# A change to a kernel

A Trainium2 kernel in Tile. Each change is traced through the code before it is run; then its result is given, and at the end why.

## The inputs

From the reference program:

~~~python
D_MODEL = 1024
BATCH = 1
SEQ = 512
DEPTH = 2
GRID_W = 64
BLOCK = 128
N_MEM = 256
EPS = 1e-6
ROPE_THETA = 10000.0
NEG_INF = -1e30
F32 = jnp.float32
A_HEADS = 4
A_DK = 64
A_DV = 2 * A_DK
B_HEADS = 8
B_Q_LORA = 256
B_KV_LORA = 128
B_NOPE = 64
B_ROPE = 32
B_DV = 64
C_HEADS = 8
C_KV_HEADS = 2
C_DH = 64
WINDOW = 128
D_HEADS = 8
D_KV_HEADS = 2
D_DH = 64
X_HEADS = 4
X_DH = 128
D_FF = 4 * D_MODEL
REL_BUCKETS = 32
REL_MAX_DIST = 128
N_BRANCH = 4
BRANCH_W = 512
IN_SIZES = (
    A_HEADS * 2 * A_DK,
    A_HEADS * 2 * A_DK,
    A_HEADS * A_DV,
    B_Q_LORA,
    B_KV_LORA,
    B_ROPE,
    C_HEADS * C_DH,
    C_KV_HEADS * C_DH,
    C_KV_HEADS * C_DH,
    D_HEADS * D_DH,
    D_KV_HEADS * D_DH,
    D_KV_HEADS * D_DH,
    N_BRANCH * D_MODEL,
)
IN_WIDTH = 7584
kernel_name = "hybrid_gated_parallel_encoder"
_drawn_inputs = setup_inputs
def setup_inputs(seed: int = 0) -> dict:
    key = jax.random.key(seed)
    ks = iter(jax.random.split(key, 40))
    L = DEPTH
    def w(shape, fan_in):
        return jax.random.normal(next(ks), shape, F32) * fan_in ** -0.5
    def gain(shape):
        return 1.0 + 0.02 * jax.random.normal(next(ks), shape, F32)
    def small(shape, sc):
        return sc * jax.random.normal(next(ks), shape, F32)
    return {
        "x": jax.random.normal(next(ks), (BATCH, SEQ, D_MODEL), F32),
        "mem": jax.random.normal(next(ks), (BATCH, N_MEM, D_MODEL), F32),
        "rel_bias": small((REL_BUCKETS, A_HEADS + C_HEADS), 0.1),
        "g_mix": gain((L, D_MODEL)),
        "w_in": w((L, D_MODEL, IN_WIDTH), D_MODEL),
        "lam": small((L, 4, A_DK), 0.1),
        "g_qk_a": gain((L, 2, A_DK)),
        "g_sub_a": gain((L, A_DV)),
        "g_cq": gain((L, B_Q_LORA)),
        "g_ckv": gain((L, B_KV_LORA)),
        "w_uq": w((L, B_Q_LORA, B_HEADS * (B_NOPE + B_ROPE)), B_Q_LORA),
        "w_ukv": w((L, B_KV_LORA, B_HEADS * (B_NOPE + B_DV)), B_KV_LORA),
        "g_qk_b": gain((L, 2, B_NOPE + B_ROPE)),
        "g_qk_c": gain((L, 2, C_DH)),
        "sink_c": small((L, C_HEADS), 0.5),
        "g_qk_d": gain((L, 2, D_DH)),
        "w_branch": w((L, N_BRANCH, BRANCH_W, D_MODEL), BRANCH_W),
        "w_out": w((L, D_MODEL, D_MODEL), D_MODEL),
        "g_x": gain((L, D_MODEL)),
        "g_mem": gain((L, D_MODEL)),
        "w_xq": w((L, D_MODEL, X_HEADS * X_DH), D_MODEL),
        "w_xkv": w((L, D_MODEL, 2 * X_HEADS * X_DH), D_MODEL),
        "g_qk_x": gain((L, 2, X_DH)),
        "w_xo": w((L, X_HEADS * X_DH, D_MODEL), X_HEADS * X_DH),
        "g_mlp": gain((L, D_MODEL)),
        "w_up": w((L, D_MODEL, D_FF), D_MODEL),
        "w_down": w((L, D_FF, D_MODEL), D_FF),
    }
def setup_inputs(seed=0):
    import zlib
    import numpy as np
    out = dict(_drawn_inputs(seed))
    spreads = {}
    factors = {'g_mix': 3.204,
     'g_qk_a': 4.329,
     'g_sub_a': 5.448,
     'g_cq': 8.0,
     'g_ckv': 8.0,
     'g_qk_b': 8.0,
     'g_qk_c': 8.0,
     'sink_c': 8.0,
     'g_qk_d': 8.0,
     'g_x': 8.0,
     'g_mem': 8.0,
     'g_qk_x': 8.0}
    for name, (base, spread) in spreads.items():
        noise = np.random.default_rng([zlib.crc32(name.encode()), seed]).standard_normal(out[name].shape)
        drawn = base * np.exp(spread * noise) if base else spread * noise
        out[name] = __import__('jax').numpy.asarray(drawn.astype(out[name].dtype))
    for name, factor in factors.items():
        out[name] = (out[name] * factor).astype(out[name].dtype)
    return out
~~~

## The kernel

This version passes the check below. Parts that the changes do not touch are left out, as marked.

~~~python
import math
from contextlib import ExitStack
import numpy as np
import concourse.bass as bass
import concourse.tile as tile
from concourse import mybir
from concourse._compat import with_exitstack
F32 = mybir.dt.float32
F32R = mybir.dt.float32r
AF = mybir.ActivationFunctionType
ALU = mybir.AluOpType
AX = mybir.AxisListType
P = 128
S = 512
D = 1024
KD = D // P
L = 2
NM = 256
EPS = 1e-6
NTB = S // P
NEG = -1e30
GATE0 = 3488
ROWS = [("aq", 64), ("ak", 64), ("cq", 64), ("ck", 64), ("dq", 64), ("dk", 64), ("bq", 96), ("bk", 96),
        ("xq", 128), ("xk", 128), ("sub", 128), ("sink", 8), ("lam", 256)]
ROW_OFF = {}
NROW = 0
# ... lines 27 to 29 left out
FEATS = [("mix", 8), ("x", 8), ("mem", 8), ("mlp", 8), ("cq", 2), ("ckv", 1)]
FEAT_OFF = {}
NFEAT = 0
# ... lines 33 to 35 left out
def _unit_widths():
    u = [("B", 0, 416)]
    u += [("A", h, 384) for h in range(4)]
    u += [("C", g, 384) for g in range(2)]
    u += [("D", g, 384) for g in range(2)]
    return u
def _plan():
    off, pos = {}, 0
    def add(key, n):
        nonlocal pos
        off[key] = (pos, n)
        pos += n * P
# ... lines 48 to 71 left out
PLAN, NWTS = _plan()
FILL = "g_gggggg|_gg|_gg|_gggggggg|g_bb|bb_bbbbg__gg|gg_bbbbbbbgb_gg_gbgbbbbgbgbb_k"
# ... lines 74 to 90 left out
):
    nc = tc.nc
    PS = bass.MemoryType.PSUM
    V, A, G, T, SY = nc.vector, nc.scalar, nc.gpsimd, nc.tensor, nc.sync
    cp = ctx.enter_context(tc.tile_pool(name="cp", bufs=1))
    sp = ctx.enter_context(tc.tile_pool(name="sp", bufs=1))
    pp = ctx.enter_context(tc.tile_pool(name="pp", bufs=1, space=PS))
    dp = ctx.enter_context(tc.tile_pool(name="dp", bufs=1, space=bass.MemoryType.DRAM))
    BUFS = dict(s=14, T=8, wst=3, whi=4, wlo=4, tok=4, spl=2, v=2, bias=2, p=5, z=2, zr=1, zg=2, yl=2, of=1, pt=3, st=24,
                sf=8)
    PB = dict(dn=2, sc=2, tr=2, pv=1, df=1)
    cnt = [0]
    def tl(tag, shape, dt=F32):
        cnt[0] += 1
        return sp.tile(shape, dt, tag=tag, name=f"{tag}{cnt[0]}", bufs=BUFS[tag])
    def slot(dt=F32R, tag="s"):
        return tl(tag, [P, 2, S], dt)
    def tslot():
        return slot(tag="T")
    def ptile():
        return tl("p", [P, S + 2])
    def ztile():
        return tl("z", [P, S])
    def stat(n):
        return tl("st", [P, 8])[:, :n]
    def fstat(n):
        return tl("sf", [P, 16])[:, :n]
    def psum(tag, dt=F32):
        cnt[0] += 1
        return pp.tile([P, S], dt, tag=tag, name=f"{tag}{cnt[0]}", bufs=PB[tag])
    def const(name, shape, dt=F32):
        return cp.tile(shape, dt, tag=name, name=name)
    def f(ap):
        return ap.bitcast(F32)
    def bc(ap, axis, n):
        a = ap.unsqueeze(axis)
        shp = list(a.shape)
        shp[axis] = n
        return a.to_broadcast(shp)
    rot = {"ev": 0, "big": 0}
    def sub_lo(dst, src, hi, eng=None):
        (eng or V).tensor_tensor(out=dst, in0=src, in1=f(hi), op=ALU.subtract)
    def evac(dst, src):
        rot["ev"] += 1
        if rot["ev"] % 2:
            A.copy(dst, src)
        else:
            V.tensor_copy(dst, src)
    def mm3(ps, lh, ll, rh, rl, first, last):
        a = T.matmul(ps, lhsT=lh, rhs=rh, start=first, stop=False)
        T.matmul(ps, lhsT=lh, rhs=rl, start=False, stop=False)
        b = T.matmul(ps, lhsT=ll, rhs=rh, start=False, stop=last)
        return a, b
    tails = {}
    def chain(key, first, last=None):
        if key in tails:
            tc.add_manual_dep(first.ins, tails[key].name,
                              mybir.DependencyInfo(mybir.DependencyClass.NoSync, mybir.DependencyReason.DATA), reason=key)
        tails[key] = (last or first).ins
    def big():
        rot["big"] += 1
        return ("dn", "dn", "df")[(rot["big"] - 1) % 3]
# ... lines 153 to 156 left out
    idf, jf = f(idr), f(jr)
    ones = const("ones", [P, P])
    V.memset(ones, 1.0)
    mhalf = const("mhalf", [P, 32])
# ... lines 161 to 174 left out
    dt_ = const("ropd_t", [P, 2, NTB, 64])
    kr_raw = const("kr_raw", [P, NTB, 32])
    kr_hl = const("kr_hl", [P, NTB, 2, 32], F32R)
    def fcol(l, name, i):
        o, _ = FEAT_OFF[name]
        return ftile[:, l, o + i:o + i + 1]
    tscr = dp.tile([12, 1024], F32, tag="tscr", name="tscr")
    def load_tables():
        for t, src_ in ((idr, ident), (jr, jrev)):
            t0 = ztile()[:, :P]
            SY.dma_start(t0, src_)
            V.tensor_copy(t, t0)
        SY.dma_start(bt_, ropb)
        SY.dma_start(dt_, ropd)
    def bias_table():
        oh = tl("spl", [P, 1024])
        SY.dma_start(oh[:32, :1023], onehot)
        rb = tl("tok", [P, 12])
        SY.dma_start(rb[:32, :], rel)
        cm = tl("spl", [P, 1024])
        SY.dma_start(cm[:12, :1023], cmask)
        for c0, c1 in ((0, 512), (512, 1023)):
            ps = psum("dn")
            T.matmul(ps[:12, :c1 - c0], lhsT=rb[:32, :], rhs=oh[:32, c0:c1], start=True, stop=True)
            V.tensor_tensor(out=cm[:12, c0:c1], in0=ps[:12, :c1 - c0], in1=cm[:12, c0:c1], op=ALU.add)
        SY.dma_start(tscr[:, :1023], cm[:12, :1023])
    def bias_tile(h, w0, n):
        t = tl("bias", [P, 896])
        a = tscr[h, :]
        SY.dma_start(t[:, :n], bass.AP(tensor=a.tensor, offset=a.offset + w0, ap=[[1, P], [1, n]]))
        return t
    def layer_tables(l):
# ... lines 207 to 211 left out
        def r(name):
            o, w = ROW_OFF[name]
            return r0[:, o:o + w] if o < cut else r1[:, o - cut:o - cut + w]
        V.scalar_tensor_tensor(out=ga, in0=r("aq"), scalar=8.0, in1=r("ak"), op0=ALU.mult, op1=ALU.mult)
        V.scalar_tensor_tensor(out=gc, in0=r("cq"), scalar=8.0, in1=r("ck"), op0=ALU.mult, op1=ALU.mult)
        V.scalar_tensor_tensor(out=gbn, in0=r("bq")[:, :64], scalar=64.0 / math.sqrt(96.0), in1=r("bk")[:, :64],
                               op0=ALU.mult, op1=ALU.mult)
        V.scalar_tensor_tensor(out=gx, in0=r("xq"), scalar=math.sqrt(128.0), in1=r("xk"), op0=ALU.mult, op1=ALU.mult)
        V.tensor_scalar(gs, r("sub"), math.sqrt(128.0) * (1.0 - lam_init), None, op0=ALU.mult)
        V.tensor_scalar(nsink, r("sink"), -1.0, None, op0=ALU.mult)
        lm = r("lam").rearrange("p (a b d) -> p a b d", a=2, b=2)
        lp = ptile()
        lpv = lp[:, :128].rearrange("p (a d) -> p a d", a=2)
        V.tensor_tensor(out=lpv, in0=lm[:, :, 0, :], in1=lm[:, :, 1, :], op=ALU.mult)
        ls = stat(4)
        V.tensor_reduce(out=ls[:, 0:2], in_=lpv, axis=AX.X, op=ALU.add)
        G.tensor_tensor(out=ls[:, 2:4], in0=econ, in1=ls[:, 0:2], op=ALU.pow)
        V.tensor_tensor(out=nlam, in0=ls[:, 3:4], in1=ls[:, 2:3], op=ALU.subtract)
        V.tensor_scalar(nlam, nlam, -lam_init, None, op0=ALU.add)
        V.tensor_copy(gqr, r("bq")[:, 64:96])
        V.tensor_scalar(gkr, r("bk")[:, 64:96], 32.0 / math.sqrt(96.0), None, op0=ALU.mult)
        V.tensor_copy(gd[:, 0:4, :], bc(r("dq"), 1, 4))
        V.tensor_scalar(gd[:, 4, :], r("dk"), 8.0, None, op0=ALU.mult)
    def wload(key, tag="wst"):
        off, n = PLAN[key]
        st = tl(tag, [P, 1024])
        i = SY.dma_start(st[:, :n], bass.AP(tensor=wts.tensor, offset=wts.offset + off, ap=[[n, P], [1, n]]))
        chain("w", i)
        hi = tl("whi", [P, 1024], F32R)
        lo = tl("wlo", [P, 1024], F32R)
        chain("wh", A.copy(hi[:, :n], st[:, :n]))
        step = n // 4 if n % 4 == 0 else n // 2
        for c in range(0, n, step):
            sub_lo(lo[:, c:c + step], st[:, c:c + step], hi[:, c:c + step], G)
        return hi[:, :n], lo[:, :n]
    def wview(w, k):
        return [x.rearrange("p (k c) -> p k c", k=k) for x in w]
    def rpow(dst, src, add, n):
        G.tensor_scalar(dst, src, add, None, op0=ALU.add)
        G.tensor_tensor(out=dst, in0=dst, in1=mhalf[:, :n], op=ALU.pow)
    class Norm:
        def __init__(self, l, gname):
            self.l, self.g = l, gname
            self.xg = [None] * KD
            self.ss = None
            self.r = self.R = self.R2 = None
        def add(self, m, x, c0=0):
            g = fcol(self.l, self.g, m)
            c = slice(c0, c0 + x.shape[1])
            if self.xg[m] is None:
                self.xg[m] = slot()
            t = self.xg[m]
            A.activation(t[:, 0, c], x, AF.Copy, scale=g)
            V.scalar_tensor_tensor(out=t[:, 1, c], in0=x, scalar=g, in1=f(t[:, 0, c]), op0=ALU.mult, op1=ALU.subtract)
            if self.ss is None:
                self.ss = tl("of", [P, S])
            if m == 0:
                A.activation(self.ss[:, c], x, AF.Square)
            else:
                q = ptile()[:, c]
                A.activation(q, x, AF.Square)
                V.tensor_tensor(out=self.ss[:, c], in0=self.ss[:, c], in1=q, op=ALU.add)
        def add_first(self, m, x):
# ... lines 275 to 278 left out
            else:
                A.activation(t[:, 0, :], x, AF.Copy, scale=g)
            V.scalar_tensor_tensor(out=t[:, 1, :], in0=x, scalar=g, in1=f(t[:, 0, :]), op0=ALU.mult, op1=ALU.subtract)
            if m < 2:
                q = tl("of", [P, S]) if m == 0 else tl("z", [P, S])
# ... lines 284 to 312 left out
    Rrow = const("Rrow", [P, S])
    def tok_proj(norm, views, width, evacf, half=None, tbs=range(NTB), tags=("dn",) * 4):
        for tb in tbs:
            ps = psum(tags[tb])
            for k in range(KD):
                hi, lo = views[k // 2]
                t = norm.xg[k]
                sl = slice(tb * P, (tb + 1) * P)
                mm3(ps[:, :width], t[:, 0, sl], t[:, 1, sl], hi[:, k % 2, :], lo[:, k % 2, :], k == 0, k == KD - 1)
            evacf(tb, ps)
        for j in range(2 if half else 0):
            half(j)
    def trans(dst, srcs, idn, rows_=P, tag="dn"):
        ps = psum(tag, F32R)
        for i, s in enumerate(srcs):
            T.transpose(ps[:rows_, i * P:(i + 1) * P], s, idn)
        evac(dst, ps[:rows_, :len(srcs) * P])
    def evac_sq(tk, ps, n, groups, ss, scale):
        if scale is None:
            A.copy(tk, ps[:, :n])
            A.activation(ps[:, :n], ps[:, :n], AF.Square)
        else:
            A.activation(tk, ps[:, :n], AF.Copy, scale=scale)
            A.activation(ps[:, :n], ps[:, :n], AF.Square, scale=scale)
        for c0, nh, d, o in groups:
            V.tensor_reduce(out=ss[:, o:o + nh], in_=ps[:, c0:c0 + nh * d].rearrange("p (h d) -> p h d", h=nh), axis=AX.X,
                            op=ALU.add)
    def split_v(hi, lo, ps, scale):
        if scale is None:
            A.copy(hi, ps)
            V.tensor_tensor(out=lo, in0=ps, in1=f(hi), op=ALU.subtract)
        else:
            A.activation(hi, ps, AF.Copy, scale=scale)
            src, h = ps, f(hi)
            if len(lo.shape) > len(hi.shape):
                src, h = bc(src, 1, 2), bc(h, 1, 2)
            V.scalar_tensor_tensor(out=lo, in0=src, scalar=scale, in1=h, op0=ALU.mult, op1=ALU.subtract)
    def front_A(l, norm, h):
        views = [wview(wload((l, "A", h, c)), k=2) for c in range(4)]
        vt = tl("v", [P, NTB, 2, P], F32R)
        Tq = tslot()
        Tk = [tslot(), tslot()]
        toks = {}
        st = {}
        def ev(tb, ps):
            j, t = divmod(tb, 2)
            if t == 0:
                toks[j] = tl("tok", [P, 2, 320])
                st[j] = fstat(8)
            r = norm.r[:, tb:tb + 1]
            split_v(vt[:, tb, 0, :], vt[:, tb, 1, :], ps[:, 256:384], r)
            evac_sq(toks[j][:, t, :256], ps, 256, [(0, 4, 64, 4 * t)], st[j], r)
        def half(j):
            tk, s = toks[j], st[j]
            rpow(s, s, 64 * EPS, 8)
            qk = tk[:, :, :256].rearrange("p t (h d) -> p t h d", h=4)
            qq, kk = qk[:, :, 0:2, :], qk[:, :, 2:4, :]
            V.tensor_tensor(out=qk, in0=qk, in1=bc(s.rearrange("p (t h) -> p t h", t=2), 3, 64), op=ALU.mult)
            for m in range(2):
                V.tensor_tensor(out=kk[:, :, m], in0=kk[:, :, m], in1=bc(ga, 1, 2), op=ALU.mult)
            sq_ = tl("spl", [P, 2, 2, 2, 64], F32R)
            sk = tl("spl", [P, 2, 2, 2, 2, 64], F32R)
            A.copy(sq_[:, :, :, 0, :], qq)
            sub_lo(sq_[:, :, :, 1, :], qq, sq_[:, :, :, 0, :])
            for m in range(2):
                kd = bc(kk[:, :, m], 2, 2)
                A.copy(sk[:, m, 0], kd)
                sub_lo(sk[:, m, 1], kd, sk[:, m, 0])
            c = slice(j * 256, j * 256 + 256)
            trans(Tq[:, :, c], [sq_[:, t, m].rearrange("p a d -> p (a d)") for m in range(2) for t in range(2)], jr)
            for m in range(2):
                trans(Tk[m][:, :, c],
                      [sk[:, m, hl, t].rearrange("p a d -> p (a d)") for hl in range(2) for t in range(2)], idr)
        tok_proj(norm, views, 384, ev, half)
        return dict(Tq=Tq, Tk=Tk, v=vt)
    def p_transpose(src, nkb, idn, dsts):
        ps = psum("tr")
        for kb in range(nkb):
            T.transpose(ps[:, kb * P:(kb + 1) * P], src[:, kb * P:(kb + 1) * P], idn)
        hi, lo = dsts
        pv = ps[:, :nkb * P].rearrange("p (k q) -> p k q", k=nkb)
        A.copy(hi, pv)
        V.tensor_tensor(out=lo, in0=pv, in1=f(hi), op=ALU.subtract)
    def attn_A(l, u, h, oslots):
        Tq, Tk, vt = u["Tq"], u["Tk"], u["v"]
        bt = bias_tile(h, 0, 896)
        o32 = tl("of", [P, S]).rearrange("p (b d) -> p b d", b=NTB)
        for pr in range(2):
            pv = psum("pv").rearrange("p (a c) -> p a c", a=2)
            for qi in range(2):
                qb = 2 * pr + qi
                nm, sm = stat(2), stat(4)
                es = []
                for m in range(2):
# ... lines 407 to 427 left out
                V.scalar_tensor_tensor(out=o32[:, qb], in0=pv[:, qi, :P], scalar=sm[:, 2:3], in1=rt, op0=ALU.mult,
                                       op1=ALU.add)
        sq = ptile()[:, :S].rearrange("p (b d) -> p b d", b=NTB)
        A.activation(sq, o32, AF.Square)
        s = stat(4)
        V.tensor_reduce(out=s, in_=sq, axis=AX.X, op=ALU.add)
        rpow(s, s, 128 * EPS, 4)
        for qb in range(NTB):
            V.scalar_tensor_tensor(out=o32[:, qb], in0=o32[:, qb], scalar=s[:, qb:qb + 1], in1=gs, op0=ALU.mult,
                                   op1=ALU.mult)
        ps = psum("tr")
        for qb in range(NTB):
            T.transpose(ps[:, qb * P:(qb + 1) * P], o32[:, qb], jf)
        o = slot()
        A.copy(o[:, 0, :], ps)
        V.tensor_tensor(out=o[:, 1, :], in0=ps, in1=f(o[:, 0, :]), op=ALU.subtract)
        oslots.append(o)
    def front_G(l, norm, br, g):
        views = [wview(wload((l, br, g, c)), k=2) for c in range(4)]
        vt = tl("v", [P, NTB, 3, 64], F32R)
        Tq = [tslot(), tslot()]
        Tk = tslot()
        toks, st = {}, {}
        def ev(tb, ps):
            j, t = divmod(tb, 2)
            if t == 0:
                toks[j] = tl("tok", [P, 2, 320])
                st[j] = fstat(10)
            r = norm.r[:, tb:tb + 1]
            split_v(vt[:, tb, 1, :], vt[:, tb, 0::2, :], ps[:, 320:384], r)
            evac_sq(toks[j][:, t, :], ps, 320, [(0, 5, 64, 5 * t)], st[j], r)
        def half(j):
            tk, s = toks[j], st[j]
            rpow(s, s, 64 * EPS, 10)
            qk = tk[:, :, :320].rearrange("p t (h d) -> p t h d", h=5)
            V.tensor_tensor(out=qk, in0=qk, in1=bc(s.rearrange("p (t h) -> p t h", t=2), 3, 64), op=ALU.mult)
            kk = qk[:, :, 4, :]
            if br == "C":
                V.tensor_tensor(out=kk, in0=kk, in1=bc(gc, 1, 2), op=ALU.mult)
            else:
                V.tensor_tensor(out=qk, in0=qk, in1=bc(gd, 1, 2), op=ALU.mult)
                rope(qk[:, :, 0:4], dt_, j, 4, 2)
                rope(qk[:, :, 4:5], dt_, j, 1, 2)
            sq_ = tl("spl", [P, 2, 4, 2, 64], F32R)
            sk = tl("spl", [P, 2, 2, 2, 64], F32R)
            A.copy(sq_[:, :, :, 0, :], qk[:, :, 0:4, :])
            sub_lo(sq_[:, :, :, 1, :], qk[:, :, 0:4, :], sq_[:, :, :, 0, :])
            A.copy(sk[:, :, 0], bc(kk, 2, 2))
            sub_lo(sk[:, :, 1], bc(kk, 2, 2), sk[:, :, 0])
            c = slice(j * 256, j * 256 + 256)
            idn = jr if br == "C" else idr
            for p in range(2):
                trans(Tq[p][:, :, c],
                      [sq_[:, t, 2 * p + i].rearrange("p a d -> p (a d)") for i in range(2) for t in range(2)], idn)
            trans(Tk[:, :, c], [sk[:, t, hl].rearrange("p a d -> p (a d)") for hl in range(2) for t in range(2)], idr)
        tok_proj(norm, views, 384, ev, half)
        return dict(Tq=Tq, Tk=Tk, v=vt)
    def rope(x, tab, j, nh, nax):
        w = nax * 32
        b2 = slice(2 * j, 2 * j + 2)
        tmp = tl("zr", [P, S])[:, :2 * nh * w].rearrange("p (t h d) -> p t h d", t=2, h=nh)
        for ax in range(nax):
            for hf in range(2):
                o, oo = 32 * ax + 16 * hf, 32 * ax + 16 - 16 * hf
                V.tensor_tensor(out=tmp[:, :, :, o:o + 16], in0=x[:, :, :, oo:oo + 16],
                                in1=bc(tab[:, 1, b2, o:o + 16], 2, nh), op=ALU.mult)
        V.tensor_tensor(out=x, in0=x, in1=bc(tab[:, 0, b2, :], 2, nh), op=ALU.mult)
        V.tensor_tensor(out=x, in0=x, in1=tmp, op=ALU.add)
    def head_pair_out(pv, of, par):
        own = slice(64 * par, 64 * par + 64)
        oth = slice(64 - 64 * par, 128 - 64 * par)
        t = ztile()
        A.copy(t[own, :], pv[oth, :])
        V.tensor_tensor(out=of[own, :], in0=pv[own, :], in1=t[own, :], op=ALU.add)
    def split_o(of, oslots):
        o = slot()
        A.copy(o[:, 0, :], of)
        sub_lo(o[:, 1, :], of, o[:, 0, :])
        oslots.append(o)
    def attn_G(l, u, br, g, oslots):
        Tq, Tk, vt = u["Tq"], u["Tk"], u["v"]
        win = br == "C"
        nkb = 3 if win else 4
        nk = nkb * P
        of = None
        for j in range(4):
# ... lines 514 to 517 left out
            bt = bias_tile(4 + hh, P, 640) if win else None
            pv = psum("pv")
            for pr in range(2):
                kb0 = pr if win else 0
                pth = tl("pt", [P, 4, 256], F32R)
# ... lines 523 to 553 left out
            if par == 1:
                split_o(of, oslots)
    def front_B0(l, norm, pre):
        views = [wview(w, k=2) for w in pre + [wload((l, "B", 0, c)) for c in range(len(pre), 4)]]
        cT = [slot(), slot(), slot()]
        toks = []
        def ev(tb, ps):
            tk = tl("tok", [P, 416])
            s = fstat(3)
            toks.append((tk, s))
            evac_sq(tk, ps, 416, [(0, 1, 256, 0), (256, 1, 128, 1), (384, 1, 32, 2)], s, norm.r[:, tb:tb + 1])
        tok_proj(norm, views, 416, ev, tags=("dn", "dn", "sc", "sc"))
        for tb in range(NTB):
# ... lines 567 to 578 left out
            for i in range(3):
                g = fcol(l, "cq", i) if i < 2 else fcol(l, "ckv", 0)
                c = slice(tb * P, (tb + 1) * P)
                split_v(cT[i][:, 0, c], cT[i][:, 1, c], ps2[:, i * P:(i + 1) * P], g)
            if tb % 2:
                b2 = slice(tb - 1, tb + 1)
                kr = kr_raw[:, b2, :]
                rope(kr.unsqueeze(2), bt_, tb // 2, 1, 1)
                A.copy(kr_hl[:, b2, 0, :], kr)
                sub_lo(kr_hl[:, b2, 1, :], kr, kr_hl[:, b2, 0, :])
        return cT
    def front_B(l, cT, p):
        hi, lo = wload((l, "uqkv", p))
        uq = [x[:, :384].rearrange("p (k c) -> p k c", k=2) for x in (hi, lo)]
        ukv = [x[:, 384:640] for x in (hi, lo)]
        vt = tl("v", [P, NTB, 4, 64], F32R)
        Tq = [tslot(), tslot()]
        Tk = [tslot(), tslot()]
        toks = []
        for tb in range(NTB):
            t = tb % 2
            ps = psum("dn")
            sl = slice(tb * P, (tb + 1) * P)
            for k in range(2):
                mm3(ps[:, :192], cT[k][:, 0, sl], cT[k][:, 1, sl], uq[0][:, k, :], uq[1][:, k, :], k == 0, k == 1)
            mm3(ps[:, 192:448], cT[2][:, 0, sl], cT[2][:, 1, sl], ukv[0], ukv[1], True, True)
            if t == 0:
                toks.append((tl("tok", [P, 2, 320]), fstat(12)))
            tk, s = toks[-1]
            split_v(vt[:, tb, 0::3, :], vt[:, tb, 1:3, :], ps[:, 320:448].rearrange("p (h d) -> p h d", h=2), None)
            evac_sq(tk[:, t, :], ps, 320, [(64, 4, 64, 6 * t), (0, 2, 32, 6 * t + 4)], s, None)
        for j in range(2):
            tk, s = toks[j]
            s3 = s.rearrange("p (t c) -> p t c", t=2)
            G.tensor_scalar(s3[:, :, 0:4], s3[:, :, 0:4], 64 * EPS, None, op0=ALU.add)
            G.tensor_scalar(s3[:, :, 4:6], s3[:, :, 4:6], 32 * EPS, None, op0=ALU.add)
            G.tensor_tensor(out=s, in0=s, in1=mhalf[:, :12], op=ALU.pow)
            qr = tk[:, :, 0:64].rearrange("p t (h d) -> p t h d", h=2)
            qk = tk[:, :, 64:320].rearrange("p t (h d) -> p t h d", h=4)
            qn, kn = qk[:, :, 0:2], qk[:, :, 2:4]
            V.tensor_tensor(out=qk, in0=qk, in1=bc(s3[:, :, 0:4], 3, 64), op=ALU.mult)
            V.tensor_tensor(out=qr, in0=qr, in1=bc(s3[:, :, 4:6], 3, 32), op=ALU.mult)
            for h in range(2):
                V.tensor_tensor(out=kn[:, :, h], in0=kn[:, :, h], in1=bc(gbn, 1, 2), op=ALU.mult)
            for t_ in range(2):
                V.tensor_tensor(out=qr[:, t_], in0=qr[:, t_], in1=bc(gqr, 1, 2), op=ALU.mult)
            rope(qr, bt_, j, 2, 1)
            sq_ = tl("spl", [P, 2, 2, 2, 96], F32R)
            sk = tl("spl", [P, 2, 2, 2, 96], F32R)
            A.copy(sq_[:, 0, :, :, 0:64], qn)
            A.copy(sq_[:, 0, :, :, 64:96], qr)
            A.copy(sk[:, 0, :, :, 0:64], kn)
            sub_lo(sq_[:, 1, :, :, 0:64], qn, sq_[:, 0, :, :, 0:64])
            sub_lo(sq_[:, 1, :, :, 64:96], qr, sq_[:, 0, :, :, 64:96])
            sub_lo(sk[:, 1, :, :, 0:64], kn, sk[:, 0, :, :, 0:64])
            for hl in range(2):
                G.tensor_copy(sk[:, hl, :, :, 64:96], f(bc(kr_hl[:, 2 * j:2 * j + 2, hl, :], 2, 2)))
            c = slice(j * 256, j * 256 + 256)
            for h in range(2):
                trans(Tq[h][:96, :, c], [sq_[:, hl, tt, h, :] for hl in range(2) for tt in range(2)], idr, 96)
                trans(Tk[h][:96, :, c], [sk[:, hl, tt, h, :] for hl in range(2) for tt in range(2)], idr, 96)
        return dict(Tq=Tq, Tk=Tk, v=vt)
    def attn_B(l, u, p, oslots):
        of = tl("of", [P, S])
        for h in range(2):
            Tq, Tk = u["Tq"][h], u["Tk"][h]
            pv = psum("pv")
            for pr in range(2):
                pth = tl("pt", [P, 4, 256], F32R)
                ptl = tl("pt", [P, 4, 256], F32R)
                for qi in range(2):
                    qb = 2 * pr + qi
                    sl = slice(qb * P, qb * P + P)
                    ps = psum("sc")
                    mm3(ps, Tq[:96, 0, sl], Tq[:96, 1, sl], Tk[:96, 0, :], Tk[:96, 1, :], True, True)
                    e = ptile()[:, :S]
                    st = stat(4)
                    V.tensor_reduce(out=st[:, 0:1], in_=ps, axis=AX.X, op=ALU.max, negate=True)
                    A.activation(e, ps, AF.Exp, bias=st[:, 0:1], accum_out=st[:, 1:2])
                    V.reciprocal(st[:, 2:3], st[:, 1:2])
                    V.tensor_scalar(e, e, st[:, 2:3], None, op0=ALU.mult)
# ... lines 660 to 667 left out
        split_o(of, oslots)
    def gate_piece(l, norm, bi, m):
        b = "ABCD".index(order[bi])
        gh, gl = wview(wload((l, "gate", b, m)), k=8)
        ps = psum("df")
        for k in range(KD):
            t = norm.xg[k]
            i = mm3(ps, gh[:, k, :], gl[:, k, :], t[:, 0, :], t[:, 1, :], k == 0, k == KD - 1)
            chain("fill", *i)
        z = tl("zg", [P, S])
        V.tensor_tensor(out=z, in0=ps, in1=norm.R, op=ALU.mult)
        A.activation(z, z, AF.Tanh, scale=0.5)
        SY.dma_start(yz[bi][m, :, 1, :], z)
    def branch_piece(l, bi, o, m, state):
# ... lines 682 to 692 left out
        ps2 = psum(big() if bi == 3 else "df")
        cs = slice((m % 2) * P, (m % 2) * P + P)
        for k in range(4):
            i = mm3(ps2, bh[:, k, cs], bl[:, k, cs], o[k][:, 0, :], o[k][:, 1, :], k == 0, k == 3)
            if bi < 3:
                chain("fill", *i)
        V.scalar_tensor_tensor(out=z, in0=z, scalar=1.0, in1=ps2, op0=ALU.add, op1=ALU.mult)
# ... lines 700 to 705 left out
        A.activation(h[:, 0, :], z, AF.Copy, scale=0.5)
        V.scalar_tensor_tensor(out=h[:, 1, :], in0=z, scalar=0.5, in1=f(h[:, 0, :]), op0=ALU.mult, op1=ALU.subtract)
        state["yh"][m] = h
    def mem_prep(l):
        mg = []
        acc = tl("tok", [P, NM]) if l == 0 else None
        for c in range(2):
            st = tl("wst", [P, 4, NM])
            SY.dma_start(st, memT[c * 512:(c + 1) * 512, :].rearrange("(k p) t -> p k t", p=P))
            for k in range(4):
                if k % 2 == 0:
                    t = slot().rearrange("p a (b t) -> p a b t", b=2)
                mem_split(l, t[:, k % 2], st[:, k, :], 4 * c + k)
                mg.append(t[:, k % 2])
                if l > 0:
                    continue
                if c == 0 and k == 0:
                    A.activation(acc, st[:, k, :], AF.Square)
                else:
                    q = tl("zr", [P, S])[:, :NM]
                    A.activation(q, st[:, k, :], AF.Square)
                    G.tensor_tensor(out=acc, in0=acc, in1=q, op=ALU.add)
        if l == 0:
            ps = psum("dn")
            for tb in range(2):
                T.matmul(ps[:, tb:tb + 1], lhsT=acc[:, tb * P:(tb + 1) * P], rhs=ones[:, 0:1], start=True, stop=True)
            V.tensor_scalar(rmem, ps[:, :2], 1.0 / D, EPS, op0=ALU.mult, op1=ALU.add)
            G.tensor_tensor(out=rmem, in0=rmem, in1=mhalf[:, :2], op=ALU.pow)
        return mg
    def mem_proj(mg, views):
        pss = [psum("dn") for _ in range(2)]
        for k in range(KD):
            hi, lo = views[k // 2]
            for tb in range(2):
                sl = slice(tb * P, (tb + 1) * P)
                mm3(pss[tb], mg[k][:, 0, sl], mg[k][:, 1, sl], hi[:, k % 2, :], lo[:, k % 2, :], k == 0, k == KD - 1)
        return pss
    def mem_k(l, mg):
        KT = [tslot().rearrange("p a (b t) -> p (a b) t", b=2) for _ in range(2)]
        views = [wview(wload((l, "xk", c)), k=2) for c in range(4)]
        pss = mem_proj(mg, views)
        for tb in range(2):
            ps = pss[tb]
            sl = slice(tb * P, (tb + 1) * P)
            sp_ = xnorm_split(ps, rmem[:, tb:tb + 1], gx)
            for hl in range(2):
                trans(KT[hl][:, :, sl], [sp_[:, hl, h * P:(h + 1) * P] for h in range(4)], idr, tag="tr")
        return KT
    def mem_v(l, mg):
        VX = [tslot() for _ in range(2)]
        pss = mem_proj(mg, [wview(wload((l, "xv", c)), k=2) for c in range(4)])
        for tb in range(2):
            rm = rmem[:, tb:tb + 1]
            A.activation(VX[0][:, tb, :], pss[tb], AF.Copy, scale=rm)
            V.scalar_tensor_tensor(out=VX[1][:, tb, :], in0=pss[tb], scalar=rm, in1=f(VX[0][:, tb, :]), op0=ALU.mult,
                                   op1=ALU.subtract)
        return VX
    def mem_split(l, t, st, k):
        g = fcol(l, "mem", k)
        A.activation(t[:, 0, :], st, AF.Copy, scale=g)
        V.scalar_tensor_tensor(out=t[:, 1, :], in0=st, scalar=g, in1=f(t[:, 0, :]), op0=ALU.mult, op1=ALU.subtract)
    def xnorm_split(ps, r, gain):
        tk = tl("tok", [P, S])
        s = fstat(4)
        evac_sq(tk, ps, S, [(0, 4, 128, 0)], s, r)
        rpow(s, s, 128 * EPS, 4)
        t3 = tk.rearrange("p (h d) -> p h d", h=4)
        V.tensor_tensor(out=t3, in0=t3, in1=bc(s, 2, P), op=ALU.mult)
        if gain is not None:
            V.tensor_tensor(out=t3, in0=t3, in1=bc(gain, 1, 4), op=ALU.mult)
        sp_ = tl("spl", [P, 2, S], F32R)
        A.copy(sp_[:, 0, :], tk)
        sub_lo(sp_[:, 1, :], tk, sp_[:, 0, :])
        return sp_
    def xattn(l, norm, KT, VX, X, nm):
        views = [wview(wload((l, "xq", c)), k=2) for c in range(4)]
        xo = [slot() for _ in range(4)]
        sps, Tqs = [], []
        def ev(tb, ps):
            sps.append(xnorm_split(ps, norm.r[:, tb:tb + 1], None))
        def proj(pr):
            tok_proj(norm, views, S, ev, tbs=(2 * pr, 2 * pr + 1))
        def q_trans(pr):
            for tb in (2 * pr, 2 * pr + 1):
                Tq = slot(tag="Tv"[pr])
                for hl in range(2):
                    trans(Tq[:, hl, :], [sps[tb][:, hl, h * P:(h + 1) * P] for h in range(4)], idr, tag="tr")
                Tqs.append(Tq)
        def attend(pr):
            for hp in range(2):
                if hp == 1 and pr == 0:
                    q_trans(1)
                pth = tl("pt", [P, 2, 2, 256], F32R)
                ptl = tl("pt", [P, 2, 2, 256], F32R)
                for qi in range(2):
                    Tq = Tqs[2 * pr + qi]
                    ps = psum("sc").rearrange("p (h k) -> p h k", h=2)
                    for i in range(2):
                        h = 2 * hp + i
                        hs = slice(h * P, (h + 1) * P)
                        mm3(ps[:, i], Tq[:, 0, hs], Tq[:, 1, hs], KT[0][:, h, :], KT[1][:, h, :], True, True)
                    st = stat(6)
                    V.tensor_reduce(out=st[:, 0:2], in_=ps, axis=AX.X, op=ALU.max, negate=True)
                    e = ptile()[:, :S].rearrange("p (h k) -> p h k", h=2)
                    for i in range(2):
                        A.activation(e[:, i], ps[:, i], AF.Exp, bias=st[:, i:i + 1], accum_out=st[:, 2 + i:3 + i])
                    V.reciprocal(st[:, 4:6], st[:, 2:4])
                    V.tensor_tensor(out=e, in0=e, in1=bc(st[:, 4:6], 2, NM), op=ALU.mult)
                    qs = slice(qi * P, qi * P + P)
                    pt = psum("tr")
                    for i in range(2):
                        for kb in range(2):
                            T.transpose(pt[:, (2 * i + kb) * P:(2 * i + kb + 1) * P], e[:, i, kb * P:(kb + 1) * P], idf)
                    pv_ = pt.rearrange("p (k q) -> p k q", k=4)
                    hi = pth[:, :, :, qs].rearrange("p h k q -> p (h k) q")
                    lo = ptl[:, :, :, qs].rearrange("p h k q -> p (h k) q")
                    A.copy(hi, pv_)
                    V.tensor_tensor(out=lo, in0=pv_, in1=f(hi), op=ALU.subtract)
                po = psum("pv").rearrange("p (h q) -> p h q", h=2)
                for i in range(2):
                    h = 2 * hp + i
                    for kb in range(2):
                        hs = slice(h * P, (h + 1) * P)
                        mm3(po[:, i], VX[0][:, kb, hs], VX[1][:, kb, hs], pth[:, i, kb, :], ptl[:, i, kb, :], kb == 0,
                            kb == 1)
                for i in range(2):
                    h = 2 * hp + i
                    ds_ = slice(pr * 256, pr * 256 + 256)
                    A.copy(xo[h][:, 0, ds_], po[:, i])
                    V.tensor_tensor(out=xo[h][:, 1, ds_], in0=po[:, i], in1=f(xo[h][:, 0, ds_]), op=ALU.subtract)
        w = []
        def out_proj(pr):
            if not w:
                w.extend(wview(wload((l, "xo", c)), k=4) for c in range(4))
            c = slice(pr * 256, pr * 256 + 256)
            for m in range(8):
                wh, wl = w[m // 2]
                cs = slice((m % 2) * P, (m % 2) * P + P)
                ps = psum(big())
                for k in range(4):
                    mm3(ps[:, :256], wh[:, k, cs], wl[:, k, cs], xo[k][:, 0, c], xo[k][:, 1, c], k == 0, k == 3)
                xv = X[m // 2][:, m % 2, c]
                V.tensor_tensor(out=xv, in0=xv, in1=ps[:, :256], op=ALU.add)
                nm.add(m, xv, 256 * pr)
        proj(0)
        proj(1)
        q_trans(0)
        attend(0)
        attend(1)
        out_proj(0)
        out_proj(1)
    order = ["B", "A", "C", "D"]
    yz = [dp.tile([KD, P, 2, S], F32, tag=f"yz{i}", name=f"yz{i}") for i in range(4)]
    YTAG = ["pt", "pt", "pt", "v", "v", "s", "s", "s"]
    xscr = dp.tile([D, S], F32, tag="xscr", name="xscr")
    X = [slot(F32) for _ in range(4)]
    norm = Norm(0, "mix")
    pre = []
    for m in range(KD):
        SY.dma_start(X[m // 2][:, m % 2, :], xT[m * P:(m + 1) * P, :])
        if m % 2 == 0:
            c = m // 2
            pre.append(wload((0, "B", 0, c), "wst" if c < 2 else "pt"))
    for m in range(KD):
        norm.add_first(m, X[m // 2][:, m % 2, :])
    for l in range(L):
        if l == 0:
            load_tables()
        norm.finish(want_row=True)
        layer_tables(l)
        src = xT
        if l > 0:
            src = xscr
            for i in range(4):
                SY.dma_start(xscr[i * 256:(i + 1) * 256, :].rearrange("(a p) t -> p a t", p=P), X[i])
# ... lines 881 to 884 left out
        def front(b, i):
            if b == "B":
                return front_B(l, cT, i)
            if b == "A":
                return front_A(l, norm, i)
            return front_G(l, norm, b, i)
        def attn(b, i, u):
            if b == "B":
                attn_B(l, u, i, oall[b])
            elif b == "A":
                attn_A(l, u, i, oall[b])
            else:
                attn_G(l, u, b, i, oall[b])
        gates = [(gate_piece, l, norm, bi, m) for bi in range(4) for m in range(8)]
        brs = [[(branch_piece, l, bi, oall[order[bi]], m, state) for m in range(8)] for bi in range(4)]
        def kvfill():
            state["kt"] = mem_k(l, state["mg"])
            state["vx"] = mem_v(l, state["mg"])
# ... lines 903 to 927 left out
        X = [None] * 4
        def out_done(m, ps):
            if m % 2 == 0:
                X[m // 2] = slot(F32)
                SY.dma_start(X[m // 2], src[m * P:(m + 2) * P, :].rearrange("(a p) t -> p a t", p=P))
            xv = X[m // 2][:, m % 2, :]
            V.tensor_tensor(out=xv, in0=xv, in1=ps, op=ALU.add)
            nx.add(m, xv)
        def out_w(c):
            return wview(wload((l, "out", c)), k=2)
# ... lines 938 to 962 left out
        G.tensor_tensor(out=R2, in0=nm_.R, in1=nm_.R, op=ALU.mult)
# ... lines 964 to 1002 left out
        norm = nn
def _pack(inputs):
    parts = []
    def kt(w):
        k = w.shape[0] // P
        return w.reshape(k, P, w.shape[1]).transpose(1, 0, 2)
    def add(a):
        parts.append(np.ascontiguousarray(a).reshape(-1))
# ... lines 1011 to 1070 left out
    def tab(angs):
        c = np.concatenate([np.cos(a) for a in angs for _ in range(2)], axis=1)
        sn = np.concatenate([sg * np.sin(a) for a in angs for sg in (-1.0, 1.0)], axis=1)
        return np.ascontiguousarray(np.stack([lay(c), lay(sn)], axis=1))
# ... lines 1075 to 1099 left out
def kernel(**inputs):
# ... lines 1101 to 1104 left out
    for name, a in _arrays(inputs).items():
        arrays[f"in_{name}_dram"] = a
        args.append(nc.dram_tensor(f"in_{name}_dram", a.shape, mybir.dt.from_np(a.dtype), kind="ExternalInput").ap())
    args.append(nc.dram_tensor("out_0_dram", (D, S), F32, kind="ExternalOutput").ap())
# ... lines 1109 to 1113 left out
~~~

## The check

Each version is built for the chip and then run in the instruction-level simulator with its race detector on. The run must end, and the outputs must be finite and agree with the reference within bounds. A version can fail by a data race, a semaphore race, a deadlock, NaN or inf, wrong values, a read of memory that it has not written, or a refusal by the build. The simulator fills memory that was never written with NaN and refuses most reads of bytes that still belong to an earlier tile. Tile gives a tile its slot at its first write; tiles of one tag take their slots in the order in which the code first writes them, while other ready work may be reordered; a deadlock over slots is found when the kernel is built.

## Change 1, to the kernel above

~~~diff
--- before.py
+++ after.py
@@ -783,56 +783,53 @@
         sps, Tqs = [], []
         def ev(tb, ps):
             sps.append(xnorm_split(ps, norm.r[:, tb:tb + 1], None))
-        def proj(pr):
-            tok_proj(norm, views, S, ev, tbs=(2 * pr, 2 * pr + 1))
+        def proj(*tbs):
+            tok_proj(norm, views, S, ev, tbs=tbs, tags=("dn", "dn", "df", "pv"))
         def q_trans(pr):
             for tb in (2 * pr, 2 * pr + 1):
                 Tq = slot(tag="Tv"[pr])
                 for hl in range(2):
                     trans(Tq[:, hl, :], [sps[tb][:, hl, h * P:(h + 1) * P] for h in range(4)], idr, tag="tr")
                 Tqs.append(Tq)
-        def attend(pr):
-            for hp in range(2):
-                if hp == 1 and pr == 0:
-                    q_trans(1)
-                pth = tl("pt", [P, 2, 2, 256], F32R)
-                ptl = tl("pt", [P, 2, 2, 256], F32R)
-                for qi in range(2):
-                    Tq = Tqs[2 * pr + qi]
-                    ps = psum("sc").rearrange("p (h k) -> p h k", h=2)
-                    for i in range(2):
-                        h = 2 * hp + i
-                        hs = slice(h * P, (h + 1) * P)
-                        mm3(ps[:, i], Tq[:, 0, hs], Tq[:, 1, hs], KT[0][:, h, :], KT[1][:, h, :], True, True)
-                    st = stat(6)
-                    V.tensor_reduce(out=st[:, 0:2], in_=ps, axis=AX.X, op=ALU.max, negate=True)
-                    e = ptile()[:, :S].rearrange("p (h k) -> p h k", h=2)
-                    for i in range(2):
-                        A.activation(e[:, i], ps[:, i], AF.Exp, bias=st[:, i:i + 1], accum_out=st[:, 2 + i:3 + i])
-                    V.reciprocal(st[:, 4:6], st[:, 2:4])
-                    V.tensor_tensor(out=e, in0=e, in1=bc(st[:, 4:6], 2, NM), op=ALU.mult)
-                    qs = slice(qi * P, qi * P + P)
-                    pt = psum("tr")
-                    for i in range(2):
-                        for kb in range(2):
-                            T.transpose(pt[:, (2 * i + kb) * P:(2 * i + kb + 1) * P], e[:, i, kb * P:(kb + 1) * P], idf)
-                    pv_ = pt.rearrange("p (k q) -> p k q", k=4)
-                    hi = pth[:, :, :, qs].rearrange("p h k q -> p (h k) q")
-                    lo = ptl[:, :, :, qs].rearrange("p h k q -> p (h k) q")
-                    A.copy(hi, pv_)
-                    V.tensor_tensor(out=lo, in0=pv_, in1=f(hi), op=ALU.subtract)
-                po = psum("pv").rearrange("p (h q) -> p h q", h=2)
+        def attend(pr, hp):
+            pth = tl("pt", [P, 2, 2, 256], F32R)
+            ptl = tl("pt", [P, 2, 2, 256], F32R)
+            for qi in range(2):
+                Tq = Tqs[2 * pr + qi]
+                ps = psum("sc").rearrange("p (h k) -> p h k", h=2)
                 for i in range(2):
                     h = 2 * hp + i
+                    hs = slice(h * P, (h + 1) * P)
+                    mm3(ps[:, i], Tq[:, 0, hs], Tq[:, 1, hs], KT[0][:, h, :], KT[1][:, h, :], True, True)
+                st = stat(6)
+                V.tensor_reduce(out=st[:, 0:2], in_=ps, axis=AX.X, op=ALU.max, negate=True)
+                e = ptile()[:, :S].rearrange("p (h k) -> p h k", h=2)
+                for i in range(2):
+                    A.activation(e[:, i], ps[:, i], AF.Exp, bias=st[:, i:i + 1], accum_out=st[:, 2 + i:3 + i])
+                V.reciprocal(st[:, 4:6], st[:, 2:4])
+                V.tensor_tensor(out=e, in0=e, in1=bc(st[:, 4:6], 2, NM), op=ALU.mult)
+                qs = slice(qi * P, qi * P + P)
+                pt = psum("tr")
+                for i in range(2):
                     for kb in range(2):
-                        hs = slice(h * P, (h + 1) * P)
-                        mm3(po[:, i], VX[0][:, kb, hs], VX[1][:, kb, hs], pth[:, i, kb, :], ptl[:, i, kb, :], kb == 0,
-                            kb == 1)
-                for i in range(2):
-                    h = 2 * hp + i
-                    ds_ = slice(pr * 256, pr * 256 + 256)
-                    A.copy(xo[h][:, 0, ds_], po[:, i])
-                    V.tensor_tensor(out=xo[h][:, 1, ds_], in0=po[:, i], in1=f(xo[h][:, 0, ds_]), op=ALU.subtract)
+                        T.transpose(pt[:, (2 * i + kb) * P:(2 * i + kb + 1) * P], e[:, i, kb * P:(kb + 1) * P], idf)
+                pv_ = pt.rearrange("p (k q) -> p k q", k=4)
+                hi = pth[:, :, :, qs].rearrange("p h k q -> p (h k) q")
+                lo = ptl[:, :, :, qs].rearrange("p h k q -> p (h k) q")
+                A.copy(hi, pv_)
+                V.tensor_tensor(out=lo, in0=pv_, in1=f(hi), op=ALU.subtract)
+            po = psum("pv").rearrange("p (h q) -> p h q", h=2)
+            for i in range(2):
+                h = 2 * hp + i
+                for kb in range(2):
+                    hs = slice(h * P, (h + 1) * P)
+                    mm3(po[:, i], VX[0][:, kb, hs], VX[1][:, kb, hs], pth[:, i, kb, :], ptl[:, i, kb, :], kb == 0,
+                        kb == 1)
+            for i in range(2):
+                h = 2 * hp + i
+                ds_ = slice(pr * 256, pr * 256 + 256)
+                A.copy(xo[h][:, 0, ds_], po[:, i])
+                V.tensor_tensor(out=xo[h][:, 1, ds_], in0=po[:, i], in1=f(xo[h][:, 0, ds_]), op=ALU.subtract)
         w = []
         def out_proj(pr):
             if not w:
@@ -847,11 +844,15 @@
                 xv = X[m // 2][:, m % 2, c]
                 V.tensor_tensor(out=xv, in0=xv, in1=ps[:, :256], op=ALU.add)
                 nm.add(m, xv, 256 * pr)
-        proj(0)
-        proj(1)
+        proj(0, 1)
         q_trans(0)
-        attend(0)
-        attend(1)
+        attend(0, 0)
+        proj(2)
+        attend(0, 1)
+        proj(3)
+        q_trans(1)
+        attend(1, 0)
+        attend(1, 1)
         out_proj(0)
         out_proj(1)
     order = ["B", "A", "C", "D"]
~~~

### Trace

1. The hunks, in the diff's order.
 - `proj(*tbs)` replaces `proj(pr)` and passes `tags=("dn", "dn", "df", "pv")` to `tok_proj`. Token block 2 now uses PSUM tag `df` (one buffer) and block 3 uses `pv` (one buffer).
 - `attend(pr, hp)` loses its `hp` loop and the embedded `q_trans(1)`. It touches `pt`, `sc`, `tr`, `pv`, `st`, `p` and the `xo` slots of tag `s`.
 - The call order becomes `proj(0, 1)`, `q_trans(0)`, `attend(0, 0)`, `proj(2)`, `attend(0, 1)`, `proj(3)`, `q_trans(1)`, `attend(1, 0)`, `attend(1, 1)`, then both `out_proj` calls.

2. Names and indices. `tok_proj` runs `for tb in tbs` with `ps = psum(tags[tb])`; `tbs` is a tuple such as (0, 1), (2,) or (3,), and `tags` has four entries. `sps` is appended in the order 0, 1, 2, 3. `q_trans(0)` reads `sps[0]` and `sps[1]`, while `q_trans(1)` reads `sps[2]` and `sps[3]` after both are appended. `attend(1, hp)` reads `Tqs[2 * pr + qi]`, entries 2 and 3, appended by `q_trans(1)` before it. Each name is bound before use.

3. Shapes and PSUM. Each tile from `psum` is [128, 512] F32 or F32R, 2 KiB, one bank. Eight banks are declared: 2+2+2+1+1. A width of 512 fits `df` and `pv` as it fits `dn`. The accumulation group of each block has a tile to itself with `start` on its first matmul, so no other group's written-bits are cleared. No operand form changes: the same engines read the same kinds of memory.

4. Does `spl` (two buffers) jam? Its first writes go `sps[0]`, `sps[1]`, `sps[2]`, `sps[3]`. `sps[2]` takes the slot of `sps[0]`, which is last read in `q_trans(0)`. Those transposes need only `sps[0]`, a `tr` bank and a `T` slot. `sps[3]` similarly follows `sps[1]`. In the old order `sps[2]` was written in code before `q_trans(0)`; the new order is easier. This tag flows.

5. The weight tags. The `xq` views hold all four `whi` and `wlo` slots until the matmuls of `proj(3)`. The next `wload` in this function is `xo`, inside `out_proj(0)`, after every `proj`. No load sits between them, so the longer lifetime by itself holds up nothing in the projection.

6. `pt` has three buffers and each `attend` takes two. The sequence is pth, ptl for (0,0), (0,1), (1,0), (1,1), the same as before. The fourth tile waits for the PV matmuls of (0,0), which depend on nothing later. `T` holds two KT, two VX and two Tq tiles. `v` holds the two later Tq tiles. These close.

7. Tag `s` has 14 slots. Who holds them while `xattn` runs?
 - `X`: `out_done` executes `X[m // 2] = slot(F32)`, four slots. `out_proj` still reads and writes `X`, so all four stay held.
 - `norm.xg`: `out_done` calls `nx.add(m, xv)`, and `add` does `self.xg[m] = slot()`, eight slots. `tok_proj` reads all eight for every block: `t = norm.xg[k]` for k in 0..7. The call to `xattn` itself is in lines left out; its parameters `norm` and `X` match these objects by the printed uses.
 - `xo = [slot() for _ in range(4)]`: each takes its slot at its first write, in the copy `A.copy(xo[h][:, 0, ds_], po[:, i])`.
 Total demanded at once if `xg` is still alive: 4 + 8 + 4 = 16, two over 14.

8. The old order by hand. `proj(0)` and `proj(1)` used only `dn` tiles, needing no `xo` write, so all reads of `xg` could end. Then eight slots came free and the four `xo` tiles fitted.

9. The new order by hand.
 - After `proj(0, 1)`: X 4 + xg 8 = 12.
 - `attend(0, 0)`: h = 0 and 1; `xo[0]` and `xo[1]` take slots 13 and 14. The tag is full. Neither can be freed before `out_proj`.
 - `proj(2)`: block 2 through `df`; it reads `xg` and frees none, as block 3 still needs all eight.
 - `attend(0, 1)`: h = 2 and 3; `po` takes the one `pv` bank once the first `po` is copied out. Then `A.copy(xo[2][:, 0, 0:256], po[:, 0])` asks for a fifteenth slot.
 That write must wait for an `xg` tile, an X tile or `xo[0]`/`xo[1]` to be released.

10. Can later work run ahead and release `xg`? Other ready work may be reordered, so `proj(3)` could go first if its own tiles were available. Its bank is `psum(tags[3])`, tag `pv`, with `PB` giving `pv=1`. The code's first-write order in `pv` is `po`(0,0), `po`(0,1), `ps` of block 3, `po`(1,0), `po`(1,1). The block 3 tile therefore takes the bank only after `po`(0,1) is released. `po`(0,1) is released after its last readers: the copies into `xo[2]` and `xo[3]` and the subtractions that follow.
 The cycle:
 - `xo[2]` waits for a slot of `s`, thus for the end of `proj(3)`;
 - `proj(3)` waits for bank `pv`;
 - `pv` waits for `po`(0,1) to be read, which is the copy into `xo[2]`.

11. Could another holder open the cycle? `X` and `xo[0]`, `xo[1]` are last touched in `out_proj`, which contracts over all four `xo[k]`, including `xo[2]`; it lies behind the cycle. Other possible `s` holders, such as the `yh` or `mg` tiles, could only make the tag fuller.

12. Does the same count condemn the passing code in `out_proj(0)`, where X 4 + xo 4 + `nm.xg` 8 = 16 again? `nm.add` of m = 6 must wait there. But the matmuls of `out_proj(0)` and `out_proj(1)` go through `big()` banks, each released by the addition into `xv`, which needs no new `s` slot. These can run ahead, `xo` is released and `nm.xg[6]` follows. So 14 slots suffice there by reordering, whereas in step 10 the single `pv` bank forbids it.

13. Remaining places: `df` for block 2 is freed by `evac_sq` into `tok`, with no `s` slot involved. Tile supplies the semaphores and the bank ordering, so no race or stale read appears in the moved code.

14. Weighing: the only fault found is the slot cycle between tags `s` and `pv`. It rests on printed counts and first-write order, and holds on every schedule. The build's scheduling should find no way forward at the first write of `xo[2]`, a deadlock over slots. The residual doubt is the unprinted call of `xattn`.

Verdict before the run: it deadlocks (chance of passing: 4 in 100).

### Result

The version deadlocked.

~~~text
DeadlockException: Deadlock detected!
Tile bias2678_15000 (needed by I-15001, InstDMACopy from kernel.py::204) is waiting for a slot of tag 'bias' of pool 'sp' (bufs=2); all of that tag's slots are held by bias2112_11798, bias2586_14521.
Tile whi1685_8914 (needed by I-8916, InstTensorCopy from kernel.py::242) is waiting for a slot of tag 'whi' of pool 'sp' (bufs=4); all of that tag's slots are held by whi1597_8434, whi1600_8443, whi1603_8452, whi1606_8461.
Tile wst1693_8939 (needed by I-8940, InstDMACopy from kernel.py::238) is waiting for a slot of tag 'wst' of pool 'sp' (bufs=3); all of that tag's slots are held by wst1684_8912, wst1687_8921, wst1690_8930.
Tile pv1652_8728 (needed by I-8729, InstMatmult from kernel.py::140) is waiting for a slot of tag 'pv' of pool 'pp' (bufs=1); all of that tag's slots are held by pv1651_8711.
Tile s1610_8470 (needed by I-8724, InstTensorCopy from kernel.py::831) is waiting for a slot of tag 's' of pool 'sp' (bufs=14); all of that tag's slots are held by s1558_8224, s1559_8227, s1561_8233, s1563_8239, s1564_8242, s1566_8249, s1581_8316, s1582_8319, s1585_8351, s1588_8382, s1589_8385, s1592_8417, s1608_8468, s1609_8469.
If the tiles on a line above must be live at the same time, raise bufs= for their tag or give some of them another tag.
  line 1110, in kernel: with tile.TileContext(nc, schedule_with_timeline_sim=True) as tc:
~~~

## Trying a fix

Step 10 found this cycle. s1610 is `xo[2]`, stuck at line 831 behind fourteen held `s` slots; pv1652 is block 3's bank, behind pv1651, `po` of `attend(0, 1)`. Block 3 must project without `pv`, so its entry in `tags` becomes `df`, keeping the change's order.

~~~diff
--- before.py
+++ after.py
@@ -785,5 +785,5 @@
             sps.append(xnorm_split(ps, norm.r[:, tb:tb + 1], None))
         def proj(*tbs):
-            tok_proj(norm, views, S, ev, tbs=tbs, tags=("dn", "dn", "df", "pv"))
+            tok_proj(norm, views, S, ev, tbs=tbs, tags=("dn", "dn", "df", "df"))
         def q_trans(pr):
             for tb in (2 * pr, 2 * pr + 1):
~~~

Block 3 takes `df` once block 2 is evacuated into `tok`, which needs no `s` slot. Its matmuls can then run ahead of the `xo[2]` copy and release eight `xg` tiles. `spl` still flows, since `sps[3]` follows `sps[1]`. The PSUM total stays eight banks. The risk is the reliance on reordering, which `out_proj` already shows working, and a hidden jam in left-out lines. Chance of passing: 88 in 100.

The patched version passed the check.

The run confirms that the deadlock is gone and the outputs pass; the patched version was not run on a chip. It does not test moving `proj(3)` earlier. The patch cures the fault for the check: the program's bank order changes and every `proj` and `attend` call keeps its place. It gives up the separate banks of blocks 2 and 3, so the matmuls of block 3 must wait until `evac_sq` has read block 2's.

## Why change 1 failed

The rule comes from the message and the check's terms: a tile waits until a slot of its tag is released, and tiles of one tag are first written in code order. Before the change all four blocks used `dn`, whose tiles are released without an `xo` write. The projections could therefore always end and release the eight `xg` slots that `xo` needed.

On a chip. The build stops while the instructions are being ordered, so no program exists and nothing reaches a chip.

The trace in hindsight. The verdict was right. Steps 7, 9 and 10 decided it and hold: 4 + 8 + 2 = 14 slots held, and block 3 behind `po` in the one-buffer `pv`.

Step 11 says that `X` is last touched in `out_proj`; that is not shown, since the code after it is partly left out and the layer loop later copies tiles of `X` to `xscr`. A longer life of `X` only keeps its four slots held, so the conclusion stands.

Step 7 inferred from parameters that `norm` and `X` are the objects built in `out_done`, as the call is left out; the full tag and the pass of the patched version agree with it. Step 11 left other `s` holders open; the 14 listed leave no room beyond this count, if it is the one held.

Step 12's claim that the 16 in `out_proj` is passable by reordering is consistent with the patched version, which keeps that code and passed.

To carry over. When work is moved behind other work and takes its tile from a tag that the other work also uses, find the earlier tile whose slot it waits for. Check whether the release of that tile needs a write into a tile whose own slot only the end of the moved work can free.
